# A change to a kernel

A Trainium2 kernel in raw Bass. Each change is traced through the code before it is run; then its result is given, and at the end why.

## The inputs

From the reference program:

~~~python
D_MODEL = 1024
BATCH = 1
SEQ = 1024
DEPTH = 1
MEM_LEN = 256
NORM_EPS = 1e-6
MLA_HEADS = 8
MLA_NOPE_DIM = 64
MLA_ROPE_DIM = 32
MLA_QK_DIM = MLA_NOPE_DIM + MLA_ROPE_DIM
MLA_V_DIM = 64
MLA_Q_RANK = 192
MLA_KV_RANK = 128
ROPE_BASE = 10000.0
Q_BLOCK = 128
HG_HEADS = 4
HG_KEY_DIM = 128
HG_VAL_DIM = 128
HG_CHUNK = 64
MLA_WIDTH = MLA_HEADS * MLA_V_DIM
HG_FWIDTH = HG_HEADS * HG_KEY_DIM
HG_WIDTH = HG_HEADS * HG_VAL_DIM
MIX_WIDTH = MLA_WIDTH + HG_WIDTH
IN_SIZES = (MLA_Q_RANK, MLA_KV_RANK, MLA_ROPE_DIM, HG_FWIDTH, HG_FWIDTH, HG_FWIDTH, HG_WIDTH, HG_WIDTH)
IN_WIDTH = sum(IN_SIZES)
X_HEADS = 4
X_HEAD_DIM = D_MODEL // X_HEADS
MOE_GROUPS = 8
MOE_PER_GROUP = 8
MOE_EXPERTS = MOE_GROUPS * MOE_PER_GROUP
MOE_TOP_K = 2
MOE_HIDDEN = 256
MOE_BLOCK = 128
_first_inputs = first_inputs
SSM_GROUP = 16
SSM_WIDTH = D_MODEL // 2
SSM_GROUPS = SSM_WIDTH // SSM_GROUP
SSM_STATE = 64
CONV_WIDTH = D_MODEL
CONV_K = 3
D_FF = 4 * D_MODEL
DT_MIN = 1e-3
DT_MAX = 1e-1
def setup_inputs(seed=0):
    out = dict(first_inputs(seed))
    for name, value in second_inputs(seed + 1).items():
        if name != "x":
            out[name + "_2"] = value
    return out
def setup_inputs(seed=0):
    import zlib
    import numpy as np
    out = dict(_drawn_inputs(seed))
    spreads = {}
    factors = {'norm_ffn': 8.0,
     'moe_w_group': 3.831,
     'moe_b_group': 8.0,
     'moe_w_expert': 4.103,
     'moe_b_expert': 8.0,
     'moe_w_gate': 3.809,
     'moe_w_up': 3.583,
     'moe_w_down': 3.585,
     'norm_mix_g_2': 59.373,
     'b_in_2': 59.419,
     'lam_re_2': 64.0,
     'lam_im_2': 64.0,
     'log_dt_2': 64.0,
     'ssm_b_re_2': 64.0,
     'ssm_b_im_2': 64.0,
     'ssm_c_re_2': 64.0,
     'ssm_c_im_2': 64.0,
     'ssm_d_2': 200.0,
     'w_glu_a_2': 3.276,
     'w_glu_b_2': 23.905,
     'conv_b_2': 200.0,
     'norm_mlp_g_2': 200.0,
     'norm_final_g_2': 22.885}
    for name, (base, spread) in spreads.items():
        noise = np.random.default_rng([zlib.crc32(name.encode()), seed]).standard_normal(out[name].shape)
        drawn = base * np.exp(spread * noise) if base else spread * noise
        out[name] = jnp.asarray(drawn.astype(out[name].dtype))
    for name, factor in factors.items():
        out[name] = (out[name] * factor).astype(out[name].dtype)
    return out
~~~

## The kernel

This version passes the check below. Parts that the changes do not touch are left out, as marked.

~~~python
import math
from contextlib import ExitStack
import numpy as np
import concourse.bass as bass
from concourse import mybir
P = 128
F32 = mybir.dt.float32
F32R = mybir.dt.float32r
BF16 = mybir.dt.bfloat16
I32 = mybir.dt.int32
ALU = mybir.AluOpType
ACT = mybir.ActivationFunctionType
AX = mybir.AxisListType.X
T = 1024
NT = T // P
D = 1024
KD = D // P
# ... lines 18 to 25 left out
LEVELS = 7
MASKED = 5
MEM = 256
XH, XD = 4, 256
G, PG, E, EH = 8, 8, 64, 256
# ... lines 31 to 46 left out
    def __init__(self, eng, sem, tally):
        self.eng, self.sem, self.tally = eng, sem, tally
# ... lines 49 to 53 left out
    def __init__(self, nc, ctx):
        self.nc, self.ctx, self.n, self.live, self.spent = nc, ctx, 0, [], []
        self.own = {}
        for e in ("vector", "scalar", "gpsimd", "tensor"):
            self.own[e] = (ctx.enter_context(nc.semaphore(f"{e}_step")), [0])
        self.arrived = [ctx.enter_context(nc.semaphore(f"weights{b}_arrived")) for b in range(2)]
        self.arrivals = [0, 0]
    def chain(self, name, eng):
        sem, tally = self.own[name]
        return Chain(eng, sem, tally)
    def sem(self, name):
        self.n += 1
        self.live.append(self.nc.alloc_semaphore(f"{name}_{self.n}"))
        return self.live[-1]
# ... lines 68 to 83 left out
def sbuf(ctx, nc, name, shape, dt=F32):
# ... lines 85 to 87 left out
    return tensor, nc.alloc_sbuf_tensor_at(other, shape, F32, offset=nc.sbuf_base - 4 * math.prod(shape[1:]))
# ... lines 89 to 92 left out
    rows = a["x"][0].rearrange("(m p) d -> p m d", p=P)
# ... lines 94 to 119 left out
    done = c.sem("loaded")
# ... lines 121 to 127 left out
def norm_transpose(c, name, src, dst, gain, tiles, keep=None):
# ... lines 129 to 131 left out
        junk = sbuf(ctx, nc, f"{name}_junk", [P, D])
        ssq = sbuf(ctx, nc, f"{name}_ssq", [P, tiles])
        rstd = sbuf(ctx, nc, f"{name}_rstd", [P, tiles])
        normed = sbuf(ctx, nc, f"{name}_normed", [P, 2, D])
        ps = psum(ctx, nc, f"{name}_ps", 4)
        squared, scale_ready, row_ready, turned, evacuated = [
            c.sem(f"{name}_{x}") for x in ("squared", "scale_ready", "row_ready", "turned", "evacuated")]
# ... lines 139 to 185 left out
def norm_split(c, name, src, dst, gain, tiles, room=None, loads=(), arrived=None, fetch=None,
               gain_in=None, ahead=None, first=None, stream=None, following=None, sums_of=None):
# ... lines 188 to 192 left out
    rows = lambda n: blocks[n][0][:, blocks[n][1]]
    part = lambda n, i: blocks[n][2][i][:, :, blocks[n][1] * P:(blocks[n][1] + 1) * P]
    with ExitStack() as ctx:
        ssq = sbuf(ctx, nc, f"{name}_ssq", [P, tiles])
        rstd = sbuf(ctx, nc, f"{name}_rstd", [P, tiles])
        if room is None:
            room = sbuf(ctx, nc, f"{name}_room", [P, 3 * D])[:]
        junk, normed = room[:, 2 * D:3 * D], room[:, 0:2 * D].rearrange("p (b d) -> p b d", b=2)
        ps = psum(ctx, nc, f"{name}_ps", 8)
        summed, rooted, inverted, row_ready, turned, high_ready, evacuated = [c.sem(f"{name}_{x}") for x in (
            "summed", "rooted", "inverted", "row_ready", "turned", "high_ready", "evacuated")]
        gain_loaded, others_in = c.sem(f"{name}_gain_loaded"), c.sem(f"{name}_others_in")
# ... lines 205 to 256 left out
                def scale(m):
                    dve.wait_ge(rooted, m + 1)
                    nc.vector.reciprocal(rstd[:, m:m + 1], rstd[:, m:m + 1]).then_inc(inverted, 1)
                    if m == 0 and gain_in:
                        dve.wait_ge(*gain_in)
                    if m >= 2:
                        dve.wait_ge(turned, m - 1)
                    dve.wait_ge(inverted, m + 1)
                    nc.vector.scalar_tensor_tensor(normed[:, m % 2], rows(m), rstd[:, m:m + 1], blocks[m][3],
                                                   ALU.mult, ALU.mult).then_inc(row_ready, 1)
# ... lines 267 to 309 left out
    def __init__(self, w, rows, src, evacuate, engine, tokens=None, then=None, finish=None, after=0,
                 ready=None, tiles=None, places=None):
        self.tiles, self.places = tiles, places
        self.w, self.rows, self.evacuate, self.engine, self.then = w, rows, evacuate, engine, then
        self.src, self.nk, self.finish, self.after, self.ready = src, w.shape[1], finish, after, ready
        self.tokens = tokens or (lambda b: slice(b * P, (b + 1) * P))
class Stream:
    def __init__(self, c, ctx, name, kp=2, cuts=2, at=None):
        self.c, self.kp, self.cuts, self.started, self.precut = c, kp, cuts, 0, 0
        raw, cut = [P, 2, kp, CH], [P, cuts, 2, kp, CH]
        if at is None:
            self.raw, self.cut = sbuf(ctx, c.nc, f"{name}_raw", raw), sbuf(ctx, c.nc, f"{name}_cut", cut)
        else:
            self.raw = c.nc.alloc_sbuf_tensor_at(f"{name}_raw", raw, F32, offset=at)
            self.cut = c.nc.alloc_sbuf_tensor_at(f"{name}_cut", cut, F32, offset=at + 4 * math.prod(raw[1:]))
# ... lines 325 to 342 left out
def project(c, name, stream, jobs, banks=8, source=None, source_at=0, side=None, following=None, fetch=None, tail=None,
            busy=(0, 0)):
# ... lines 345 to 347 left out
    n, started, before, precut = len(pieces), stream.started, list(c.arrivals), stream.precut
# ... lines 349 to 351 left out
    stream.started = stream.precut = 0
# ... lines 353 to 370 left out
        taken = [sum(len(t) for t, j in zip(tiles[:i], jobs) if j.engine == job.engine) for i, job in enumerate(jobs)]
# ... lines 372 to 519 left out
        turned, high_ready, emptied = [c.sem(f"{name}_{x}") for x in ("turned", "high_ready", "emptied")]
# ... lines 521 to 546 left out
        turned = c.sem(f"{name}_turned")
# ... lines 548 to 582 left out
        bias = sbuf(ctx, nc, f"{name}_bias", [P, n])
        total = sbuf(ctx, nc, f"{name}_total", [P, n])
        inv = sbuf(ctx, nc, f"{name}_inv", [P, n])
        scored, bias_ready, probs_ready, turned, mixed, stored = [
            c.sem(f"{name}_{x}") for x in
            ("scored", "bias_ready", "probs_ready", "turned", "mixed", "stored")]
# ... lines 589 to 689 left out
        top, bias, total, inv = [sbuf(ctx, nc, f"{name}_{x}", [P, n]) for x in ("top", "bias", "total", "inv")]
        scored, bias_ready, probs_ready, scaled, turned, mixed, stored = [
            c.sem(f"{name}_{x}") for x in
            ("scored", "bias_ready", "probs_ready", "scaled", "turned", "mixed", "stored")]
# ... lines 694 to 829 left out
    meaned, rooted = c.sem(f"{name}_meaned"), c.sem(f"{name}_rooted")
# ... lines 831 to 845 left out
def wide_norm(c, name, x, junk, ssq, width, gain, store=None):
# ... lines 847 to 849 left out
    rooted, scaled = c.sem(f"{name}_rooted"), c.sem(f"{name}_scaled")
# ... lines 851 to 919 left out
        merged, turned, copied, update, stepped, summed, evacuated = [per_slot(n) for n in (
            "merged", "turned", "copied", "update", "stepped", "summed", "evacuated")]
# ... lines 922 to 1113 left out
    def __init__(self, c, name, x, dst, gain, gain_in, rows, junk, ssq, rstd):
        self.c, self.nc, self.x, self.dst, self.gain, self.gain_in = c, c.nc, x, dst, gain, gain_in
        self.rows, self.junk, self.ssq, self.rstd = rows, junk, ssq, rstd
        self.summed, self.rooted, self.inverted, self.row_ready, self.turned, self.high_ready, self.split = [
            c.hold_sem(f"{name}_rows_{n}") for n in (
                "summed", "rooted", "inverted", "row_ready", "turned", "high_ready", "split")]
    def row(self, m):
        return self.rows[m % len(self.rows)]
# ... lines 1122 to 1126 left out
    def root(self, act, m):
        self.nc.scalar.activation(self.junk, self.x[:, m].rearrange("p (a b) -> p a b", a=self.junk.shape[1]),
                                  ACT.Square, accum_out=self.ssq[:, m:m + 1]).then_inc(self.summed, 1)
        act.wait_ge(self.summed, m + 1)
        self.nc.scalar.activation(self.rstd[:, m:m + 1], self.ssq[:, m:m + 1], ACT.Sqrt, bias=self.c.eps[:, 0:1],
                                  scale=1.0 / D).then_inc(self.rooted, 1)
    def scale(self, dve, m):
        dve.wait_ge(self.rooted, m + 1)
        self.nc.vector.reciprocal(self.rstd[:, m:m + 1], self.rstd[:, m:m + 1]).then_inc(self.inverted, 1)
        if m == 0:
            dve.wait_ge(*self.gain_in)
        if m >= len(self.rows):
            dve.wait_ge(self.turned, m - len(self.rows) + 1)
        dve.wait_ge(self.inverted, m + 1)
        self.nc.vector.scalar_tensor_tensor(self.row(m), self.x[:, m], self.rstd[:, m:m + 1], self.gain,
                                            ALU.mult, ALU.mult).then_inc(self.row_ready, 1)
# ... lines 1143 to 1154 left out
    def beside_sums(self, act, added, before):
        for m in range(NT):
            act.wait_ge(added, before + m + 1)
            self.root(act, m)
            if m >= 5:
                self.high(act, m - 5)
        self.high(act, 3)
    def after_sum(self, dve, b):
        if b is None:
            self.scale(dve, 3)
            for m in range(NT // 2):
                self.low(dve, m)
        elif 2 <= b < 5:
            self.scale(dve, b - 2)
    def first_split(self, pe):
        pe.wait_ge(self.split, 1)
    def turned_after(self, pe, added, before):
        for m in range(NT // 2):
            pe.wait_ge(added, before + 2 * m + 2)
            self.turn_row(pe, m)
    def last_stores(self, sp):
        pass
# ... lines 1177 to 1193 left out
class RopeTables(Side):
    def __init__(self, c, mla_in, posi, cos, sin, kn, small, gains, room, bounds, keep, key):
        self.c, self.mla_in, self.posi, self.cos, self.sin, self.kn = c, mla_in, posi, cos, sin, kn
        self.rstd, self.under = small[:, 0:2], small[:, 2]
        self.gain, self.other = gains
# ... lines 1199 to 1204 left out
        self.junk = room[:, 7 * half:7 * half + QR + KVR + ROPE]
        self.dve = self.act = None
        self.angle_ready, self.trig_ready, self.summed, self.rooted = [
            c.hold_sem(f"rope_{n}") for n in ("angle_ready", "trig_ready", "summed", "rooted")]
# ... lines 1209 to 1217 left out
    def scalar_steps(self, act):
# ... lines 1219 to 1224 left out
        for m in range(NT):
            for first, n, ssq in parts:
                ins = nc.scalar.activation(self.junk[:, first:first + n], self.mla_in[:, m, first:first + n], ACT.Square,
                                           accum_out=ssq[:, m:m + 1])
# ... lines 1229 to 1242 left out
        nc.scalar.activation(self.lb1, self.lb, ACT.Sigmoid, scale=-1.0).then_inc(self.bounded, 1)
# ... lines 1244 to 1247 left out
        for d in range(2):
# ... lines 1249 to 1251 left out
            for h in range(HH):
                nc.scalar.activation(self.keep[:, d, h], self.keep[:, d, h], ACT.Identity,
                                     bias=self.lb[:, d, h:h + 1], scale=self.lb1[:, d, h:h + 1])
# ... lines 1255 to 1298 left out
    at = [0]
# ... lines 1300 to 1321 left out
        turned, w_in, q_made, kv_made, tables_made = [c.sem(f"prep_{n}") for n in (
            "turned", "weights_in", "q_made", "kv_made", "tables_made")]
# ... lines 1324 to 1530 left out
def mix_first(c, a, x):
    nc = c.nc
    with ExitStack() as ctx:
# ... lines 1534 to 1546 left out
        with ExitStack() as hg:
# ... lines 1548 to 1553 left out
            def s(n, shape, dt=F32):
                t = nc.alloc_sbuf_tensor_at(n, shape, dt, offset=behind[0])
                behind[0] += -(-4 * math.prod(shape[1:]) // 32) * 32
                return t
# ... lines 1558 to 1582 left out
            with low_:
                stream = Stream(c, low_, "mix_w", kp=1, cuts=3)
                low_.enter_context(nc.sbuf_tensor("mix_small", [P, (behind[0] - nc.sbuf_base) // 4], F32))
# ... lines 1586 to 1623 left out
        with ExitStack() as w_:
            pair = [sbuf(w_, nc, f"mix_out_{n}", [P, KD, T]) for n in ("high", "low")]
            stream = c.memory.stream
            c.recycle(0)
            back = c.sem("residual_back")
# ... lines 1629 to 1636 left out
def add_jobs(c, src, w, x, back=None):
    nc = c.nc
    def add(i):
        at = slice(i * CH, (i + 1) * CH)
# ... lines 1641 to 1646 left out
class MemoryRows:
    TOP = 16 * 1024
    def __init__(self, c, a):
        nc = c.nc
        self.a, self.c = a, c
        at = nc.sbuf_top - self.TOP
# ... lines 1653 to 1658 left out
        self.memT = [nc.alloc_sbuf_tensor_at(f"x_memT{i}", [P, KD, MEM], F32,
                                             offset=self.stream_at - 4 * KD * MEM * (i + 1)) for i in range(2)]
        self.junk = nc.alloc_sbuf_tensor_at("x_mem_junk", [P, D], F32, offset=at - 4 * D)
        self.ssq = nc.alloc_sbuf_tensor_at("x_mem_ssq", [P, MEM // P], F32, offset=at - 4 * D - 32)
        self.rstd = nc.alloc_sbuf_tensor_at("x_mem_rstd", [P, MEM // P], F32, offset=at - 4 * D - 64)
        self.stream = Stream(c, None, "x_w", at=self.stream_at)
    def fetch(self, sp):
        a = self.a
        for t, src in ((self.mem[:], a["mem"][0].rearrange("(m p) d -> p m d", p=P)),
                       (self.gains[:, 0], a["norm_mem"].to_broadcast([P, D])),
                       (self.gains[:, 1], a["norm_cross"].to_broadcast([P, D]))):
            sp.dma_start(t, src).then_inc(self.fetched, 16)
class MemoryTurned(Side):
    def __init__(self, c, rows):
        self.c, self.nc, self.rows = c, c.nc, rows
        self.summed, self.rooted, self.inverted, self.row_ready, self.turned, self.high_ready, self.split = [
            c.sem(f"x_mem_{n}") for n in (
                "summed", "rooted", "inverted", "row_ready", "turned", "high_ready", "split")]
# ... lines 1677 to 1680 left out
    def scalar(self, act, s):
# ... lines 1682 to 1685 left out
        for m in range(MEM // P):
            self.nc.scalar.activation(r.junk[:], r.mem[:, m], ACT.Square,
                                      accum_out=r.ssq[:, m:m + 1]).then_inc(self.summed, 1)
# ... lines 1689 to 1704 left out
    def turned_after(self, pe, added, before):
        for m in range(MEM // P):
            pe.wait_ge(added, before + 2 * m + 2)
            pe.wait_ge(self.row_ready, m + 1)
            for k in range(KD):
                ins = self.nc.tensor.transpose(self.sums(m)[:, k], self.rows.mem[:, m, k * P:(k + 1) * P],
                                               self.c.ident[:])
            ins.then_inc(self.turned, 1)
    def beside_sums(self, act, added, before):
        for m in range(MEM // P):
            act.wait_ge(self.turned, m + 1)
            self.nc.scalar.activation(self.part(m, 0).bitcast(F32R), self.sums(m), ACT.Copy).then_inc(
                self.high_ready, 1)
    def after_sum(self, dve, b):
        if b is None:
            for m in range(MEM // P):
                dve.wait_ge(self.high_ready, m + 1)
                self.nc.vector.tensor_tensor(self.part(m, 1).bitcast(F32R), self.sums(m), self.part(m, 0),
                                             ALU.subtract).then_inc(self.split, 1)
    def last_stores(self, sp):
        pass
class RowsNorm(Side):
    banks = 6
    def __init__(self, c, x, dst, gain, room, ssq, rstd, small_in):
        self.c, self.x, self.dst, self.gain, self.ssq, self.rstd = c, x, dst, gain, ssq, rstd
        self.small_in = small_in
        self.junk, self.normed = room[:, 2 * D:3 * D], room[:, 0:2 * D].rearrange("p (b d) -> p b d", b=2)
        self.summed, self.rooted, self.inverted, self.row_ready, self.turned, self.high_ready, self.split = [
            c.hold_sem(f"x_rows_{n}") for n in (
                "summed", "rooted", "inverted", "row_ready", "turned", "high_ready", "split")]
# ... lines 1735 to 1743 left out
    def scalar(self, act, s):
# ... lines 1745 to 1748 left out
        for m in self.due(s, -1):
            nc.scalar.activation(self.junk, self.x[:, m], ACT.Square,
                                 accum_out=self.ssq[:, m:m + 1]).then_inc(self.summed, 1)
# ... lines 1752 to 1777 left out
class KeyNorm(Side):
    def __init__(self, c, kv, q, ssq, q_ssq, squares, junk, gain, other):
        self.c, self.kv, self.q, self.ssq, self.q_ssq, self.gain, self.other = c, kv, q, ssq, q_ssq, gain, other
        self.squares, self.junk = squares, junk
        self.dve = self.act = None
        self.summed, self.rooted, self.q_summed = [c.hold_sem(f"x_k_{n}") for n in ("summed", "rooted", "q_summed")]
# ... lines 1784 to 1829 left out
def memory_attention(c, name, q, kv, kT, qT, gain, q_ssq, out, rows):
# ... lines 1831 to 1838 left out
    with ExitStack() as ctx:
# ... lines 1840 to 1842 left out
        top, bias, total, inv = [sbuf(ctx, nc, f"{name}_{x}", [P, n]) for x in ("top", "bias", "total", "inv")]
# ... lines 1844 to 1870 left out
        with nc.Block() as block:
            @block.tensor
            def _(pe):
                for k, (what, m, g) in enumerate(items):
                    if k >= 6:
                        pe.wait_ge(taken_in[k % 2], k // 2 - 2)
                    src = kv if what == "k" else q
# ... lines 1878 to 1955 left out
            def _(act):
                nc.scalar.activation(q_ssq, q_ssq, ACT.Sqrt, bias=c.eps[:, 0:1], scale=1.0 / XD).then_inc(rooted, 1)
                take_in(act, 0, lambda o, t: nc.scalar.activation(o, t, ACT.Copy))
                def exps(i):
# ... lines 1960 to 1963 left out
                    nc.scalar.activation(probs[:, i % 3], ps_s[:, i % 3, :MEM], ACT.Exp, bias=bias[:, i:i + 1],
                                         scale=q_ssq[:, h, m:m + 1], accum_out=total[:, i:i + 1]).then_inc(
# ... lines 1966 to 1978 left out
                    if i >= per + 5 and (i - per - 5) % per == 0:
                        split((i - per - 5) // per)
# ... lines 1981 to 1987 stand in the diff
        kv = s("x_kv", [P, MEM // P, kv_cols])
        hT, high = twins(ctx, nc, "x_hT", "x_high", [P, KD, T])
# ... lines 1990 to 1992 left out
        memT, stream = rows.memT, rows.stream
        assert nc.sbuf_base == rows.stream_at
        s("x_stream_place", [P, 6 * stream.kp * CH])
        gain, other = s("x_gain", [P, 2]), s("x_other", [P, 2])
        ssq, q_ssq = s("x_ssq", [P, MEM // P, XH]), s("x_q_ssq", [P, XH, NT])
        def job(src, dst, i, w, engine):
            copy = (lambda o, t: nc.scalar.activation(o, t, ACT.Copy)) if engine == "scalar" else (
                lambda o, t: nc.vector.tensor_copy(o, t))
            return Job(columns(w, i), True, src, lambda b, ps: copy(dst[:, b, i * CH:(i + 1) * CH], ps), engine)
        kv_jobs = [job(memT, kv, i, a["x_w_kv"][0], "scalar") for i in range(kv_cols // CH)]
        q_jobs = [job(pair, q, i, a["x_w_q"][0], "vector") for i in range(D // CH)]
        out_jobs = add_jobs(c, pair, a["x_w_o"][0], x)
# ... lines 2005 to 2007 left out
        def fetch(sp):
            with nc.allow_non_contiguous_dma("small parameters"):
                for t, src in small:
                    sp.dma_start(t, src).then_inc(small_in, 16)
        project(c, "x_kv_up", stream, kv_jobs, banks=MEM // P, following=q_jobs, fetch=fetch,
                side=RowsNorm(c, x, pair, rows.gains[:, 1], room, s("x_rows_ssq", [P, NT]), s("x_rows_rstd", [P, NT]),
                              (small_in, 16 * len(small))))
        norms = KeyNorm(c, kv, q, ssq[:], q_ssq[:], kT[:].rearrange("p (a b) t -> p a (b t)", a=XH)[:, :, 0:XD],
                        rows.gains[:, :, 0:XD], gain[:], other[:])
# ... lines 2017 to 2023 stand in the diff
    do(nc.vector.scalar_tensor_tensor(eq, eq, -8.0, ids, ALU.mult, ALU.add))
# ... lines 2025 to 2031 stand in the diff
    over_weights = lambda name, shape, back: nc.alloc_sbuf_tensor_at(name, shape, F32, offset=nc.sbuf_base - back)
    hT = over_weights("ffn_hT", [P, KD, T], 3 * down + 4 * KD * T)
    wr = over_weights("rt_w", [P, KD, NE], down)
# ... lines 2035 to 2038 left out
    BUF = 7
    base = nc.sbuf_base
# ... lines 2041 to 2052 stand in the diff
        atpos = own_two[:].rearrange("p b d -> p (b d)").rearrange("p (k m q) -> p k m q", k=2, q=P)
        ids8, tok = s("rt_ids8", [P, NT, 8]), s("rt_tok", [P, NT])
        first_slot = s("rt_first_slot", [P, 1, E])
# ... lines 2056 to 2064 left out
        pick = [picks[:, k * NT * E:(k + 1) * NT * E].rearrange("p (m g l) -> p m g l", g=G, l=PG) for k in range(2)]
        atblk = picks[:, 0:2 * NT * NBLK].rearrange("p (k m b) -> p k m b", k=2, b=NBLK)
        both, ones, before = s("rt_both", [P, NT, E], BF16), s("rt_ones", [P, P], BF16), s("rt_before", [P, P], BF16)
        nb, high = s("rt_nb", [P, 1, E]), s("rt_high", [P, 1, E])
# ... lines 2069 to 2077 stand in the diff
        ps_r = ps
        sums = lambda m: ps[:, 2 * (m % 2):2 * (m % 2) + 2, :].rearrange("p b (k t) -> p (b k) t", t=P)
# ... lines 2080 to 2082 left out
        def take(act, h):
            act.wait_ge(made, 4 * (h + 1))
            nc.scalar.activation(lgT[:, h * CH:(h + 1) * CH], ps_l[:NE, h], ACT.Copy).then_inc(taken, 1)
        blocks = following(base, list(c.live), (ps[:, 0:2], ps[:, 2:4], ps_b[:, 0:1], ps_l))
        with nc.Block() as block:
# ... lines 2088 to 2095 stand in the diff
                rows_kept(sp)
                load_down(sp, a, weights, 2, 2, 4)
# ... lines 2098 to 2103 left out
            def _(pool):
                it = lambda t, pat, base, mul: nc.gpsimd.iota(t, pat, base=base, channel_multiplier=mul,
# ... lines 2106 to 2111 left out
                nc.gpsimd.tensor_copy(before[:], c.before[:]).then_inc(indices, 1)
                pool.wait_ge(turned, NT)
                rows_kept(pool)
                for b in range(BUFS):
                    nc.gpsimd.memset(early.rows[:, b], 0.0).then_inc(early.cleared, 1)
                pool.wait_ge(early.cleared, BUFS)
                for n in range(BUFS):
# ... lines 2119 to 2122 left out
            def _(act):
                def root(m):
# ... lines 2125 to 2141 stand in the diff
                for k, t in enumerate((ex, m2)):
                    act.wait_ge(exps, k + 1)
                    nc.scalar.activation(t[:], t[:], ACT.Exp).then_inc(exps_done, 1)
                blocks.scalar(act)
# ... lines 2146 to 2163 stand in the diff
                                            ALU.mult).then_inc(evacuated, 1)
                for h in range(2):
                    dve.wait_ge(back, h + 1)
                    nc.vector.tensor_tensor(lg[:, 4 * h:4 * h + 4], ps_b[:, h, :4 * NE].rearrange(
                        "p (m n) -> p m n", n=NE), bias[:].to_broadcast([P, 4, NE]), ALU.add).then_inc(logits_ready, 1)
                do = c.chain("vector", dve)
                dve.wait_ge(logits_ready, 2)
                v = nc.vector
                do(nc.vector.tensor_reduce(gm[:], lg[:, :, 0:G], AX, ALU.max))
                nc.vector.tensor_tensor(ex[:], lg[:, :, 0:G], gm[:].unsqueeze(2).to_broadcast([P, NT, G]),
                                        ALU.subtract).then_inc(exps, 1)
                dve.wait_ge(indices, 6)
                pick_first(nc, do, lg[:, :, 0:G], gm[:], first[:], ids8[:], eq[:], gh[:])
                do(nc.vector.tensor_tensor(prod, lg[:, :, G:].rearrange("p m (g l) -> p m g l", l=PG),
                                           gh[:].unsqueeze(3).to_broadcast([P, NT, G, PG]), ALU.mult))
# ... lines 2179 to 2185 left out
                for k in range(2):
                    do(nc.vector.tensor_tensor(pick[k], gh[:].unsqueeze(3).to_broadcast([P, NT, G, PG]),
# ... lines 2188 to 2233 left out
                nc.vector.tensor_copy(early.itok[:, 0:BUFS], tokv[:, 0:BUFS]).then_inc(early.indexed, BUFS)
# ... lines 2235 to 2241 left out
            def _(pe):
                def logits(m):
                    pe.wait_ge(evacuated, m + 1)
                    at = slice(m * P, (m + 1) * P)
                    for k in range(KD):
                        ins = nc.tensor.matmul(ps_l[:NE, m // 4, (m % 4) * P:(m % 4 + 1) * P], wr[:, k], hT[:, k, at],
                                               start=(k == 0), stop=(k == KD - 1))
                    ins.then_inc(made, 1)
                def turn_back(h):
                    pe.wait_ge(taken, h + 1)
# ... lines 2252 to 2254 left out
                    ins.then_inc(back, 1)
                for m in range(NT + 1):
                    if m < NT:
                        pe.wait_ge(row_ready, m + 1)
                        if m >= 2:
                            pe.wait_ge(evacuated, m - 1)
                        for k in range(KD):
                            ins = nc.tensor.transpose(ps[:, 2 * (m % 2) + k // 4, (k % 4) * P:(k % 4 + 1) * P],
# ... lines 2263 to 2269 stand in the diff
                        turn_back(0)
                turn_back(1)
# ... lines 2272 to 2274 left out
                for m in range(NT):
                    for i in range(m + 1):
                        nc.tensor.matmul(ps_r[:, 0, m * E:(m + 1) * E], (before if i == m else ones)[:],
# ... lines 2278 to 2283 left out
                for i, (k, m) in enumerate(n):
# ... lines 2285 to 2304 left out
def load_half(sp, a, weights, w, parts, expert, h, i):
    wgu, gu_in = weights[0], weights[2]
    src = a[("moe_w_gate", "moe_w_up")[i]][0, bass.ds(expert + h, 1)].rearrange("o (p k) n -> p (o k n)", p=P)
    sp.dma_start(wgu[:, w * parts + h, i].rearrange("p k n -> p (k n)"), src).then_inc(gu_in[w], 16)
def load_down(sp, a, weights, w, parts, expert):
    wd, d_in = weights[1], weights[3]
    for h in range(parts):
        src = a["moe_w_down"][0, bass.ds(expert + h, 1)].rearrange("o (p k) n -> p (o k n)", p=P)
        sp.dma_start(wd[:, w * parts + h].rearrange("p k n -> p (k n)"), src).then_inc(d_in[w], 16)
class Gathers:
    def __init__(self, c, name, sem, xn, slot_tok, depth, rows, itok):
        self.nc, self.xn, self.slot_tok, self.depth, self.rows, self.itok = c.nc, xn, slot_tok, depth, rows, itok
        self.gathered = [sem(f"{name}_gathered{b}") for b in range(depth)]
        self.cleared, self.indexed, self.gathers = [sem(f"{name}_{x}") for x in ("cleared", "indexed", "gathers")]
        self.rows_turned = None
    def gather(self, pool, n, b, column):
        nc, d = self.nc, self.depth
        if column is not None:
            source = self.slot_tok[:, bass.ds(column if isinstance(column, int) else pool.snap(column), 1)]
            wait_for(pool, self.rows_turned, n - d + 1)
            nc.gpsimd.tensor_copy(self.itok[:, b:b + 1], source).then_inc(self.indexed, 1)
# ... lines 2326 to 2332 left out
class ExpertSteps:
    def __init__(self, c, ctx, name, a, xn, y, gain, slot_tok, slot_row, depth, small, parts, slots, weights, gathers, like=None, base=0, banks=None):
# ... lines 2335 to 2339 left out
        def s(n, shape, dt=F32):
            nonlocal end
            t = c.nc.alloc_sbuf_tensor_at(f"{name}_{n}", shape, dt, offset=end)
            end += -(-4 * math.prod(shape[1:]) // 32) * 32
            return t
# ... lines 2345 to 2449 left out
BUFS = 3
# ... lines 2451 to 2463 left out
class ExpertBlocks:
    def __init__(self, c, a, xn, y, gain, slot_tok, slot_row, weights, gathers, oend, ov_expert, ov_count):
        self.c, self.nc, self.oend, self.ov_expert, self.ov_count = c, c.nc, oend, ov_expert, ov_count
        self.make = lambda base, banks: ExpertSteps(
            c, None, "moe", a, xn, y, gain, slot_tok, slot_row, BUFS, 1, 2, 3, weights, gathers, None, base, banks)
# ... lines 2469 to 2478 left out
    def gpsimd(self, pool):
# ... lines 2480 to 2490 left out
        for b in range(BUFS):
            pool.wait_ge(st.scattered[b], 16 * len(range(b, PAIRED, BUFS)))
# ... lines 2493 to 2505 left out
    def vector(self, dve):
# ... lines 2507 to 2510 left out
        for at in (slice(0, 16), slice(16, OVB)):
            ids = st.ids[:, at]
            n = ids.shape[-1]
            do(nc.vector.tensor_tensor(st.before[:, :n], oend[:].to_broadcast([P, n, E]),
                                       ids.unsqueeze(2).to_broadcast([P, n, E]), ALU.is_le))
            do(nc.vector.tensor_reduce(st.ends[:, at], st.before[:, :n], AX, ALU.add))
# ... lines 2517 to 2530 left out
def moe_first(c, a, x):
    nc = c.nc
    xn = nc.dram_tensor("ffn_rows", [T, D], F32).ap()
# ... lines 2534 to 2544 stand in the diff
        router(c, a, x, gain, w1[:], w2[:], slot_tok[:], slot_row[:], oend, weights, xn, gathers, first.begin)
        c.recycle(0)
        with ExitStack() as run:
            st = first.steps
            one = (weights[0][:, 0:1], weights[1][:, 0:1], [c.sem("over_gate_up_in")], [c.sem("over_down_in")])
            st = ExpertSteps(c, run, "over", a, xn, y, gain, slot_tok, slot_row, 1, 1, 1, 1, one,
                             Gathers(c, "over", c.sem, xn, slot_tok[:], 1, rows, itok), st)
# ... lines 2552 to 2594 left out
class ExpertSums:
    def __init__(self, c, x, places, residual, moved):
        self.c, self.nc, self.x, self.places, self.residual, self.moved = c, c.nc, x, places, residual, moved
        self.src = c.results.rearrange("(m p k) d -> p m k d", p=P, k=2)
        self.got = [c.sem(f"sum_rows{m}_in") for m in range(NT)]
        self.shared, self.first, self.added = [c.sem(f"sum_{n}") for n in ("shared", "first", "added")]
    def place(self, m):
        return self.places[m % 4]
    def load(self, sp, m):
        sp.dma_start(self.place(m), self.src[:, m]).then_inc(self.got[m], 16)
    def store(self, sp, m):
        sp.dma_start(self.residual[:, m * D:(m + 1) * D], self.x[:, m]).then_inc(self.moved, 16)
    def rest(self, sp, load_one, n):
        for m in range(NT):
            sp.wait_ge(self.added, m + 1)
# ... lines 2610 to 2618 left out
    def scalar(self, act, m):
# ... lines 2620 to 2622 left out
        row = self.place(m)[:, 1]
        self.nc.scalar.activation(row, row, ACT.Copy, scale=self.c.shares[1][:, m:m + 1]).then_inc(self.shared, 1)
# ... lines 2625 to 2630 left out
    def gpsimd(self, pool):
        for m in range(NT):
            pool.wait_ge(self.shared, m + 1)
            pool.wait_ge(self.first, m + 1)
            self.nc.gpsimd.tensor_tensor(self.x[:, m], self.x[:, m], self.place(m)[:, 1],
                                         ALU.add).then_inc(self.added, 1)
# ... lines 2637 to 2642 left out
def s5_relay(sp, a, relaid, done):
# ... lines 2644 to 2648 left out
    for i, src in enumerate([a["b_in_2"][0, SW + i * D:SW + (i + 1) * D] for i in range(5)]
                            + [a["conv_w_2"][0, i] for i in range(3)] + [a["conv_b_2"][0]]):
        sp.dma_start(small[:, i], src.rearrange("(k p) -> p k", p=P)).then_inc(done, 16)
        n += 1
    for two in range(2):
        h = slice(two * SN, (two + 1) * SN)
        for dst, src in ((lr, a["lam_re_2"][0, two::2].rearrange("q n -> n q")),
# ... lines 2656 to 2659 left out
            sp.dma_start(dst[h], src).then_inc(done, 16)
# ... lines 2661 to 2674 left out
class Spaces:
    def __init__(self, c, a, relaid, u, first, second, third, small, first_free):
# ... lines 2677 to 2745 left out
class Convolution(Side):
    def __init__(self, c, convolve, source, high, low):
        self.c, self.convolve, self.source, self.high, self.low = c, convolve, source, high, low
        self.high_ready, self.low_ready = c.hold_sem("conv_high_ready"), c.hold_sem("conv_low_ready")
        self.dve = self.act = None
# ... lines 2751 to 2776 left out
class Split(Side):
    def __init__(self, c, src, pair, first):
        self.c, self.src, self.pair, self.first = c, src, pair, first
        self.high_ready, self.low_ready = [c.hold_sem(f"m2_split_{n}") for n in (
            "high_ready", "low_ready")]
# ... lines 2782 to 2793 left out
class Gelu(Side):
    banks = 4
    def __init__(self, c, y, z, high, low):
        self.c, self.y, self.z, self.high, self.low = c, y, z, high, low
        self.dve = self.act = self.pe = None
        self.gelu_ready, self.made, self.high_ready = [c.hold_sem(f"z_{n}") for n in ("gelu_ready", "made", "high_ready")]
        self.took = c.hold_sem("z_taken")
# ... lines 2801 to 2860 left out
class Parameters(Side):
    def __init__(self, spaces):
        self.x = spaces
        self.dve = self.act = None
# ... lines 2865 to 2884 left out
    def vector_steps(self, dve):
# ... lines 2886 to 2907 left out
        done = 1
# ... lines 2909 to 2969 left out
class Recurrence(Side):
# ... lines 2971 to 2973 left out
    def __init__(self, spaces, parameters):
        self.x, self.parameters = spaces, parameters
        self.dve = self.act = self.pe = self.sp = None
        self.spent = 0.0
# ... lines 2978 to 3231 left out
def mix_second(c, a, x):
# ... lines 3233 to 3236 left out
    with ExitStack() as ctx:
        s = lambda n, shape, dt=F32: sbuf(ctx, nc, n, shape, dt)
        base = nc.sbuf_base
# ... lines 3240 to 3242 left out
        residual = nc.dram_tensor("residual", [P, NT * D], F32).ap()
# ... lines 3244 to 3247 left out
        with ExitStack() as early:
# ... lines 3249 to 3251 left out
            stream = Stream(c, early, "m2_w")
            ubias = s("m2_ubias", [P, SG, SC])
            laid = s("m2_laid", [P, 9, KD])
            bias, cw, cb = laid[:, 0:5], laid[:, 5:8], laid[:, 8]
# ... lines 3256 to 3280 left out
            input_job = [Job(columns(w_in[:, 0:SW], 0), True, pair, lambda b, ps: v.tensor_tensor(
# ... lines 3282 to 3383 left out
    def __init__(self, c, a, x, gain, junk, ssq, rstd):
        self.c, self.nc, self.a, self.x = c, c.nc, a, x
        self.gain, self.junk, self.ssq, self.rstd = gain, junk, ssq, rstd
        self.out = c.out[0].rearrange("(m p) d -> p m d", p=P)
        self.gain_in, self.summed, self.rooted, self.inverted, self.scaled = [c.sem(f"fin_{n}") for n in (
            "gain_in", "summed", "rooted", "inverted", "scaled")]
    def beside_sums(self, act, added, before):
        nc, x, ssq, rstd = self.nc, self.x, self.ssq, self.rstd
        for m in range(NT):
            act.wait_ge(added, before + m + 1)
            nc.scalar.activation(self.junk, x[:, m], ACT.Square, accum_out=ssq[:, m:m + 1]).then_inc(self.summed, 1)
            act.wait_ge(self.summed, m + 1)
            nc.scalar.activation(rstd[:, m:m + 1], ssq[:, m:m + 1], ACT.Sqrt, bias=self.c.eps[:, 0:1],
                                 scale=1.0 / D).then_inc(self.rooted, 1)
    def turned_after(self, pe, added, before):
        pass
    def after_sum(self, dve, b):
        if b is None:
            for m in range(NT - 2, NT):
                self.scale(dve, m)
        elif b >= 2:
            self.scale(dve, b - 2)
    def scale(self, dve, m):
        nc, x, rstd = self.nc, self.x, self.rstd
        if m == 0:
            dve.wait_ge(self.gain_in, 16)
        dve.wait_ge(self.rooted, m + 1)
        nc.vector.reciprocal(rstd[:, m:m + 1], rstd[:, m:m + 1]).then_inc(self.inverted, 1)
        dve.wait_ge(self.inverted, m + 1)
        nc.vector.scalar_tensor_tensor(x[:, m], x[:, m], rstd[:, m:m + 1], self.gain,
                                       ALU.mult, ALU.mult).then_inc(self.scaled, 1)
    def last_stores(self, sp):
        sp.dma_start(self.gain, self.a["norm_final_g_2"].unsqueeze(0).to_broadcast([P, D])).then_inc(
            self.gain_in, 16)
        for m in range(NT):
            sp.wait_ge(self.scaled, m + 1)
            sp.dma_start(self.out[:, m], self.x[:, m]).then_inc(self.c.stored, 16)
        sp.wait_ge(self.c.stored, 16 * NT)
# ... lines 3422 to 3428 left out
def program(nc, a, out, stages=("mix", "cross", "moe", "mix2")):
    with ExitStack() as ctx:
# ... lines 3431 to 3433 left out
        c.relaid = nc.dram_tensor("s5_laid_out", [P, S5_RAW + 8 * P + 9 * KD], F32).ap()
# ... lines 3435 to 3458 left out
~~~

## The check

Each version is built for the chip and then run in the instruction-level simulator with its race detector on. The run must end, and the outputs must be finite and agree with the reference within bounds. A version can fail by a data race, a semaphore race, a deadlock, NaN or inf, wrong values, a read of memory that it has not written, or a refusal by the build. The simulator fills memory that was never written with NaN and refuses most reads of bytes that still belong to an earlier tile.

## Change 1, to the kernel above

~~~diff
--- before.py
+++ after.py
@@ -1981,7 +1981,7 @@
 def cross_first(c, a, x):
     nc = c.nc
     kv_cols = 2 * XH * XD
-    rows = c.memory
+    rows, base = c.memory, nc.sbuf_base
     with ExitStack() as ctx:
         s = lambda n, shape, dt=F32: sbuf(ctx, nc, n, shape, dt)
         kT = s("x_kT", [P, XH * 2, MEM])
@@ -2017,7 +2017,45 @@
         project(c, "x_q_up", stream, q_jobs, side=norms, following=out_jobs, busy=(0, 14))
         memory_attention(c, "x_attn", q, kv, kT, hT, gain, q_ssq[:], pair, rows)
         c.recycle(0)
-        project(c, "x_out", stream, out_jobs)
+        c.first_rows = FirstRows(c, a, x, base)
+        project(c, "x_out", stream, out_jobs, tail=c.first_rows)
+class FirstRows:
+    ROOTED, SCALED = 5, 2
+    def __init__(self, c, a, x, base):
+        nc = c.nc
+        self.c, self.nc, self.a, self.x, self.base = c, nc, a, x, base
+        self.rows = nc.alloc_sbuf_tensor_at("ffn_first_rows", [P, BUFS, D], F32, offset=base)
+        self.gain = nc.alloc_sbuf_tensor_at("ffn_first_gain", [P, KD], F32, offset=base + 4 * BUFS * D)
+        self.ssq, self.rstd = [nc.alloc_sbuf_tensor_at(f"ffn_{n}", [P, NT], F32, offset=nc.sbuf_top - at)
+                               for n, at in (("ssq", 64), ("rstd", 32))]
+        self.summed, self.rooted, self.inverted, self.row_ready, self.gain_loaded = [c.sem(f"ffn_{n}") for n in (
+            "summed", "rooted", "inverted", "row_ready", "gain_loaded")]
+    def root(self, act, m, junk):
+        nc, ssq, rstd = self.nc, self.ssq, self.rstd
+        nc.scalar.activation(junk, self.x[:, m], ACT.Square, accum_out=ssq[:, m:m + 1]).then_inc(self.summed, 1)
+        act.wait_ge(self.summed, m + 1)
+        nc.scalar.activation(rstd[:, m:m + 1], ssq[:, m:m + 1], ACT.Sqrt, bias=self.c.eps[:, 0:1],
+                             scale=1.0 / D).then_inc(self.rooted, 1)
+    def scale(self, dve, m, row):
+        nc, rstd = self.nc, self.rstd
+        dve.wait_ge(self.rooted, m + 1)
+        nc.vector.reciprocal(rstd[:, m:m + 1], rstd[:, m:m + 1]).then_inc(self.inverted, 1)
+        dve.wait_ge(self.inverted, m + 1)
+        nc.vector.tensor_scalar(row.rearrange("t (k p) -> t p k", p=P), self.x[:, m].rearrange("t (p k) -> t p k", p=P),
+                                rstd[:, m:m + 1], None, ALU.mult).then_inc(self.row_ready, 1)
+    def beside_sums(self, act, added, before):
+        for m in range(self.ROOTED):
+            act.wait_ge(added, before + m + 1)
+            self.root(act, m, self.rows[:, BUFS - 1])
+    def after_sum(self, dve, b):
+        if b in (2, 4):
+            self.scale(dve, b // 2 - 1, self.rows[:, b // 2 - 1])
+    def turned_after(self, pe, added, before):
+        pass
+    def last_stores(self, sp):
+        with self.nc.allow_non_contiguous_dma("small parameters"):
+            sp.dma_start(self.gain[:], self.a["norm_ffn"][0].rearrange("(p k) -> p k", p=P)).then_inc(
+                self.gain_loaded, 16)
 def pick_first(nc, do, v, mx, first, ids, eq, oh):
     wide = lambda t: t.unsqueeze(2).to_broadcast([P, NT, 8])
     do(nc.vector.tensor_tensor(eq, v, wide(mx), ALU.is_equal))
@@ -2025,7 +2063,7 @@
     do(nc.vector.tensor_reduce(first, eq, AX, ALU.min))
     do(nc.vector.tensor_tensor(oh, eq, wide(first), ALU.is_equal))
 def router(c, a, x, gain, w1, w2, slot_tok, slot_row, oend, weights, xn, early, following):
-    nc = c.nc
+    nc, ahead_rows = c.nc, c.first_rows
     c.recycle(0)
     NE = G + E
     down = 4 * 2 * (EH // P) * D
@@ -2041,12 +2079,10 @@
     with ExitStack() as ctx:
         s = lambda n, shape, dt=F32: sbuf(ctx, nc, n, shape, dt)
         bias, lg = s("rt_bias", [P, 1, NE]), s("rt_logits", [P, NT, NE])
-        loads = [(gain[:], a["norm_ffn"][0].rearrange("(p k) -> p k", p=P)),
-                 (wr[:, :, 0:G], a["moe_w_group"][0].rearrange("(p k) n -> p k n", p=P)),
+        loads = [(wr[:, :, 0:G], a["moe_w_group"][0].rearrange("(p k) n -> p k n", p=P)),
                  (wr[:, :, G:], a["moe_w_expert"][0].rearrange("(p k) n -> p k n", p=P)),
                  (bias[:, 0, 0:G], a["moe_b_group"][0].unsqueeze(0).to_broadcast([P, G])),
                  (bias[:, 0, G:], a["moe_b_expert"][0].unsqueeze(0).to_broadcast([P, E]))]
-        ssq, rstd = s("ffn_ssq", [P, NT]), s("ffn_rstd", [P, NT])
         own_two = s("ffn_normed_own", [P, 2, D])
         row = lambda m: (early.rows[:, m % BUF] if m % BUF < BUFS else own_two[:, m % BUF - BUFS]
                          if m % BUF < 5 else kept_two[:, m % BUF - 5])
@@ -2069,9 +2105,10 @@
         dest, blk, pos, val = [s(f"rt_{n}", [P, 2, NT]) for n in ("dest", "blk", "pos", "val")]
         free, rowv, tokv = s("rt_free", [P, NBLK]), s("rt_rowv", [P, NBLK]), s("rt_tokv", [P, NBLK])
         ps, ps_l, ps_b = psum(ctx, nc, "ffn_ps", 4), psum(ctx, nc, "ffn_logitsT_ps", 2), psum(ctx, nc, "ffn_logits_ps", 2)
-        gain_loaded, loaded, summed, rooted, inverted, row_ready, turned, evacuated, made, taken, back, logits_ready = [
-            c.sem(f"ffn_{n}") for n in ("gain_loaded", "loaded", "summed", "rooted", "inverted", "row_ready", "turned",
-                                        "evacuated", "logits_made", "logits_taken", "logits_back", "logits_ready")]
+        loaded, turned, evacuated, made, taken, back, logits_ready = [
+            c.sem(f"ffn_{n}") for n in ("loaded", "turned", "evacuated", "logits_made", "logits_taken", "logits_back",
+                                        "logits_ready")]
+        row_ready = ahead_rows.row_ready
         kept = [c.sem(f"ffn_kept{b}") for b in range(BUF)]
         indices, exps, exps_done, picked, ranked, placed, filled, summed_up, slotted = [c.sem(f"rt_{n}") for n in (
             "indices", "exps", "exps_done", "picked", "ranked", "placed", "filled", "summed_up", "slotted")]
@@ -2088,8 +2125,8 @@
             @block.sync
             def _(sp):
                 with nc.allow_non_contiguous_dma("small parameters"):
-                    for i, (t, src) in enumerate(loads):
-                        sp.dma_start(t, src).then_inc(loaded if i else gain_loaded, 16)
+                    for t, src in loads:
+                        sp.dma_start(t, src).then_inc(loaded, 16)
                 for n in range(2):
                     load_expert_weights(sp, a, weights, n, 2, 2 * n)
                 sp.wait_ge(logits_ready, 2)
@@ -2125,17 +2162,13 @@
                     if m >= BUF:
                         act.wait_ge(turned, m - BUF + 1)
                         act.wait_ge(kept[m % BUF], 16 * (m // BUF))
-                    nc.scalar.activation(row(m), x[:, m], ACT.Square, accum_out=ssq[:, m:m + 1]).then_inc(summed, 1)
-                    act.wait_ge(summed, m + 1)
-                    nc.scalar.activation(rstd[:, m:m + 1], ssq[:, m:m + 1], ACT.Sqrt, bias=c.eps[:, 0:1],
-                                         scale=1.0 / D).then_inc(rooted, 1)
-                for m in range(3):
-                    root(m)
+                    ahead_rows.root(act, m, row(m))
+                done = ahead_rows.ROOTED
                 for m in range(NT):
                     act.wait_ge(row_ready, m + 1)
                     nc.scalar.dma_start(xn[m * P:(m + 1) * P, :], row(m)).then_inc(kept[m % BUF], 16)
-                    if m + 3 < NT:
-                        root(m + 3)
+                    if m + done < NT:
+                        root(m + done)
                     if m % 4 == 0 and m:
                         take(act, 0)
                 take(act, 1)
@@ -2146,18 +2179,11 @@
             @block.vector
             def _(dve):
                 def scale(m):
-                    dve.wait_ge(rooted, m + 1)
-                    nc.vector.reciprocal(rstd[:, m:m + 1], rstd[:, m:m + 1]).then_inc(inverted, 1)
-                    dve.wait_ge(inverted, m + 1)
-                    nc.vector.tensor_scalar(row(m).rearrange("t (k p) -> t p k", p=P),
-                                            x[:, m].rearrange("t (p k) -> t p k", p=P), rstd[:, m:m + 1], None,
-                                            ALU.mult).then_inc(row_ready, 1)
-                scale(0)
-                scale(1)
-                dve.wait_ge(gain_loaded, 16)
+                    ahead_rows.scale(dve, m, row(m))
+                dve.wait_ge(ahead_rows.gain_loaded, 16)
                 for m in range(NT):
-                    if m + 2 < NT:
-                        scale(m + 2)
+                    if m + ahead_rows.SCALED < NT:
+                        scale(m + ahead_rows.SCALED)
                     dve.wait_ge(turned, m + 1)
                     nc.vector.tensor_tensor(hT[:, :, m * P:(m + 1) * P], sums(m),
                                             gain[:].unsqueeze(2).to_broadcast([P, KD, P]),
@@ -2263,7 +2289,7 @@
                                                       row(m)[:, k * P:(k + 1) * P], c.ident[:])
                         ins.then_inc(turned, 1)
                     if m == 1:
-                        pe.wait_ge(loaded, 16 * (len(loads) - 1))
+                        pe.wait_ge(loaded, 16 * len(loads))
                     if m:
                         logits(m - 1)
                     if m == 6:
@@ -2534,11 +2560,12 @@
     y = c.results
     with ExitStack() as ctx:
         s = lambda n, shape, dt=F32: sbuf(ctx, nc, n, shape, dt)
-        gain = s("ffn_gain", [P, KD])
+        assert nc.sbuf_base == c.first_rows.base
+        rows, gain = s("moe_rows", [P, BUFS, D]), s("ffn_gain", [P, KD])
         w1, w2 = c.shares
         slot_tok, slot_row = s("slot_tok", [P, NBLK], I32), s("slot_row", [P, NBLK], I32)
         ov_expert, ov_count, oend = s("ov_expert", [1, OVB], I32), s("ov_count", [1, 1], I32), s("rt_oend", [P, 1, E])
-        rows, itok = s("moe_rows", [P, BUFS, D]), s("moe_itok", [P, 8], I32)
+        itok = s("moe_itok", [P, 8], I32)
         weights = expert_weights(c, ctx, "moe", 3, 2, c.hold_sem)
         gathers = Gathers(c, "moe", c.hold_sem, xn, slot_tok[:], BUFS, rows, itok)
         first = ExpertBlocks(c, a, xn, y, gain, slot_tok, slot_row, weights, gathers, oend, ov_expert, ov_count)
~~~

### Trace

1. The hunks in order.
 - `cross_first` records `base = nc.sbuf_base` before any allocation.
 - `FirstRows` is new. It makes rows and gain at `base`, `ssq` and `rstd` at `sbuf_top - 64` and `sbuf_top - 32`, and five semaphores. It becomes the `tail` of `x_out`.
 - `router` takes `c.first_rows` before `c.recycle(0)`.
 - The gain load and the local `ssq`/`rstd` leave the router.
 - The local semaphores `gain_loaded, summed, rooted, inverted, row_ready` go.
 - SP's loads all increment `loaded`.
 - ACT's root loop starts at row 5 and DVE's scale loop at row 2.
 - PE waits for `16 * len(loads)`.
 - `moe_first` puts `moe_rows` and `ffn_gain` first.

2. Space at `base`. Rows take 3*1024*4 = 12288 bytes and gain 8*4 = 32, so `base` to `base + 12320`. The printed tensors there are `x_kT`, 8*256*4 = 8192 bytes, then `x_kv`, 2*2048*4 = 16384, ending at 24576. Does `x_out` still need those? `out_jobs = add_jobs(c, pair, a["x_w_o"][0], x)` reads the pair, the weights and `x`. `memory_attention` was the last printed user of `kv` and `kT`, and it runs in its own `nc.Block()` before the tail. The overlay falls on dead bytes.

3. Space at the top. `MemoryRows` begins at `sbuf_top - TOP`, 16 KiB. The memory rows (2*1024*4 = 8 KiB) and the gains (2*1024*4 = 8 KiB) fill it. So `ssq` and `rstd` probably cover the end of those; the allocating lines are left out. Both were consumed by `MemoryTurned` and `RowsNorm`, before `x_out`.
 Can a router tensor reach the last 64 bytes? The old router itself allocated `ffn_ssq` and `ffn_rstd`, 32 bytes each, with the same `s`. Removing them ends the stacked allocations at least 64 bytes below the former end, which fitted. In `moe_first` only the order changes: rows 12288 and gain 32 move, the sum stays. The stacked tensors therefore cannot enter the top 64 bytes.

4. Names. `ffn_first_rows` and `moe_rows` must coincide. `assert nc.sbuf_base == c.first_rows.base` fixes the start, and the next line allocates rows, then gain, giving offsets 0 and 12288, the same as `base + 4 * BUFS * D`. Both shapes match: [P,3,1024] and [P,8]. Bytes written under the first name are thus initialised when PE reads `row(0)`, `row(1)` and DVE reads `gain`. Row 2 holds only the square junk before router `scale(2)` overwrites it.

5. The tail's counts. `beside_sums` runs m = 0..4 with `act.wait_ge(added, before + m + 1)`, as the printed final norm does for a like sum project. For m=0 ACT squares `x[:,0]` into row 2, `summed` becomes 1, the wait for 1 passes, `rooted` becomes 1. For m=4 both become 5. Each square overwrites row 2 only after `wait_ge(summed, m + 1)` of the previous trip.
 DVE's `after_sum` at b=2 calls `scale(0)`, needing `rooted` 1, hence `added` one past `before`; at b=4 `scale(1)` needs two. Sums 0..2 and 0..4 were already issued on DVE by then, so no cycle. At b=None nothing runs. `reciprocal` is followed by a wait on `inverted`, which covers the stale read of a [P,1] scalar that the Trainium skill's VectorE page describes. Ends: `rooted` 5, `inverted` 2, `row_ready` 2.

6. Operands. Square on ScalarE writes an SBUF row with an accumulator output; `tensor_scalar` reads `x` and writes a row permuted, exactly the removed router expression. The gain DMA is issued from SP, inside `allow_non_contiguous_dma`. All are legal, and the four methods match those of the printed final norm.

7. The router's trips. ACT, m=0: `row_ready` ≥ 1 holds; row 0 is stored; `root(5)` uses `kept_two[0]`. m=1: `root(6)`. m=2: `root(7)` uses `row(7)` = `early.rows[:, 0]`, guarded by `turned` ≥ 1 and `kept[0]` ≥ 16. m=3..7: `m + 5 < 8` fails.
 DVE, m=0: `scale(2)` needs `rooted` 3, already 5; m=1: `scale(3)`, m=2: `scale(4)` into `own_two`. m=3: `scale(5)` needs 6. m=5: `scale(7)` needs `rooted` 8, so it follows the guarded `root(7)`. m=6 and 7 issue no scale. PE waits `row_ready` 8 at its last row: 2 + 6 = 8. No circle: `root(7)` needs PE's turn of row 0, ready since the earlier project.

8. Loads. `loads` now has four entries, all on `loaded`: 4*16 = 64, and PE waits for `16 * len(loads)` = 64. Formerly five entries and a wait of 16*4, the same. `gain_loaded` receives one 16 from `last_stores`, and DVE waits 16 before the first use of `gain`. Completion may come after the project's block; the wait still covers it.

9. Do the five semaphores survive `c.recycle(0)` in `router`? They come from `c.sem`, so they enter `self.live`, whereas `moe` gathers and many sides use `c.hold_sem`. If that recycle cleared everything live, `row_ready` would restart at 0, reach only 6, and DVE's `gain_loaded` wait would never end. The deciding lines, 68 to 83, are left out. The printed constructor keeps two lists, `self.live` and `self.spent`, which is the form of a delayed recycle: what is live becomes spent and is released later. The tail is made after `c.recycle(0)` in `cross_first`, one recycle before its last use. The router's next recycle is in `moe_first`, after the router. The question stays open, without a printed line that proves a clear.

10. Later reuse. GPSIMD's clears of `early.rows` come after `turned` ≥ NT and `rows_kept(pool)`, so the new early writes are long consumed. PSUM use in the router and the bank layout are unchanged.

11. Weighing. Counts, overlay, sizes and waits agree. The riskiest new access is the router's use of `row_ready` and `gain_loaded` across the recycle; printed evidence leans to survival through `live`/`spent`, and the junk of `root(7)` in row 0 is closed by `act.wait_ge(turned, m - BUF + 1)` and `act.wait_ge(kept[m % BUF], 16 * (m // BUF))`. The forecast is a pass, with a hang as the chief alternative.

Verdict before the run: it passes the check (chance of passing: 66 in 100).

### Result

The version read memory that it had not written, or went out of bounds.

~~~text
RuntimeError: Attempt to read data for sbuf tensor ffn_gain (id: 108) accessed memory that's potentially conflicting with
  - ffn_first_gain_9629 (line 2028, 
~~~

## Trying a fix

Step 4 already holds this fault: it takes equal offsets under two names for initialised bytes. `ffn_gain`, id 108, is the tensor read; `ffn_first_gain_9629`, line 2028, is the conflicting owner, and the rest of the message is cut. `moe_rows` over `ffn_first_rows` is the same slip, so `moe_first` must reuse both earlier tensors.

~~~diff
--- before.py
+++ after.py
@@ -2562,5 +2562,6 @@
         s = lambda n, shape, dt=F32: sbuf(ctx, nc, n, shape, dt)
         assert nc.sbuf_base == c.first_rows.base
-        rows, gain = s("moe_rows", [P, BUFS, D]), s("ffn_gain", [P, KD])
+        s("moe_first_place", [P, BUFS * D + KD])
+        rows, gain = c.first_rows.rows, c.first_rows.gain
         w1, w2 = c.shares
         slot_tok, slot_row = s("slot_tok", [P, NBLK], I32), s("slot_row", [P, NBLK], I32)
~~~

Rows and gain are now written and read through one tensor each, as `x_stream_place` reserves bytes for the stream's own tensors. The place takes 4 * (3072 + 8) = 12320 bytes, so every later offset stays. The failed read stands behind waits for `inverted` 3 and `gain_loaded` 16, which suggests that the counts survive the recycle. What remains is a left-out use of the space or a later hidden fault. Chance of passing: 80 in 100.

The patched version passed the check.

The pass confirms that the reservation and the shared tensors satisfy the check; the patched version was not run on a chip. The patch only quiets the check: bytes, offsets, loads and waits stay as they were, and no overlap is given up. The text before this run calls `moe_rows` over `ffn_first_rows` "the same slip" and says that both tensors must be reused; the naming is the same, but the run does not bear out a refusal of that pair. The failed gain read also stands behind `dve.wait_ge(turned, m + 1)`, so PE had already transposed `row(0)` through `moe_rows`, and the printed message names only the gain. No run shared the gain alone, so whether the rows had to be shared is not shown.

## Why change 1 failed

The rule comes from the stated check: most reads of bytes that still belong to an earlier tensor are refused, even where address, data and wait are right. Before the change the router loaded the gain into `gain[:]`, the tensor that its DVE then read, and every row was written and read through `row(m)`. On these lines a chip would read the intended gain, since offset 12288 matches and `gain_loaded` reaches 16, so only the checker objects.

The trace in hindsight. Step 4 went wrong: "Bytes written under the first name are thus initialised when PE reads `row(0)`, `row(1)` and DVE reads `gain`." It proved equal addresses and assumed that the checker follows addresses; the run shows this false for the gain, not for the rows. The check's text, "refuses most reads of bytes that still belong to an earlier tile", beside the two gain allocations and no write under the second, showed the refusal beforehand. Step 8 then closed the gain read on its semaphore alone.

Step 9's doubt about `c.recycle(0)` also touches the patched version, which leaves those semaphores alone; it passed, so the feared hang did not occur there.

Step 3 says only that `ssq` and `rstd` probably cover the end of the memory rows and gains; the allocating lines are left out, as it notes, so that stays unproved.

To carry over. When a change fills a buffer ahead under one tensor name and a later stage allocates its own tensor at the same offset, check that each read goes through the name under which its bytes were last written, or that the later stage writes them under its own name first; equal addresses and a correct wait do not by themselves satisfy this simulator.
